# A change to a kernel

A Trainium2 kernel in raw Bass. Each change is traced through the code before it is run; then its result is given, and at the end why.

## The inputs

From the reference program:

~~~python
D_MODEL = 1024
BATCH = 1
SEQ = 1024
DEPTH = 2
DEC_BATCH = 8
DEC_SEQ = 4
PAST_LEN = 2048
PAGE_SIZE = 128
N_MIXERS = 2
N_MLA_LAYERS = (DEPTH + 1) // 2
N_RWKV_LAYERS = DEPTH // 2
N_META = 16
D_FF = 4 * D_MODEL
RMS_EPS = 1e-6
NEG_INF = -1e30
MLA_HEADS = 8
QK_NOPE = 128
QK_ROPE = 64
V_HEAD = 128
Q_LORA = 3 * D_MODEL // 8
KV_LORA = D_MODEL // 4
ROPE_THETA = 10000.0
ATTN_SCALE = (QK_NOPE + QK_ROPE) ** -0.5
Q_BLOCK = 128
RWKV_HEAD = 64
RWKV_HEADS = D_MODEL // RWKV_HEAD
DECAY_LORA = 64
AAA_LORA = 64
GATE_LORA = 128
GN_EPS = 64e-5
kernel_name = 'mla_rwkv7_hybrid_step'
~~~

The reference program's inputs, by name, type and shape:

~~~text
x_prompt: float32 [1, 1024, 1024]
x_sample: float32 [8, 4, 1024]
cache_kv_latent: float32 [1, 160, 128, 256]
cache_k_rope: float32 [1, 160, 128, 64]
state_wkv: float32 [1, 8, 16, 64, 64]
state_shift: float32 [1, 8, 1024]
page_table: int32 [8, 16]
meta_tokens: float32 [16, 1024]
norm_mix: float32 [2, 1024]
norm_ffn: float32 [2, 1024]
norm_final: float32 [1024]
mla_w_qkv_a: float32 [1, 1024, 704]
mla_q_a_norm: float32 [1, 384]
mla_kv_a_norm: float32 [1, 256]
mla_w_q_b: float32 [1, 384, 1536]
mla_w_kv_b: float32 [1, 256, 2048]
mla_w_o: float32 [1, 1024, 1024]
rwkv_mu: float32 [1, 6, 1024]
rwkv_w_r: float32 [1, 1024, 1024]
rwkv_w_k: float32 [1, 1024, 1024]
rwkv_w_v: float32 [1, 1024, 1024]
rwkv_w_o: float32 [1, 1024, 1024]
rwkv_decay_w0: float32 [1, 1024]
rwkv_decay_w1: float32 [1, 1024, 64]
rwkv_decay_w2: float32 [1, 64, 1024]
rwkv_a_w0: float32 [1, 1024]
rwkv_a_w1: float32 [1, 1024, 64]
rwkv_a_w2: float32 [1, 64, 1024]
rwkv_g_w1: float32 [1, 1024, 128]
rwkv_g_w2: float32 [1, 128, 1024]
rwkv_k_k: float32 [1, 1024]
rwkv_k_a: float32 [1, 1024]
rwkv_r_k: float32 [1, 16, 64]
rwkv_ln_w: float32 [1, 1024]
rwkv_ln_b: float32 [1, 1024]
ffn_w_up: float32 [2, 1024, 4096]
ffn_w_down: float32 [2, 4096, 1024]
~~~

## The kernel

This version passes the check below. Parts that the changes do not touch are left out, as marked.

~~~python
from contextlib import ExitStack
import concourse.bass as bass
from concourse import mybir
F32 = mybir.dt.float32
F32R = mybir.dt.float32r
I32 = mybir.dt.int32
ALU = mybir.AluOpType
ACT = mybir.ActivationFunctionType
AX = mybir.AxisListType.X
P = 128
D = 1024
KT = D // P
NMETA, SEQ = 16, 1024
NP = NMETA + SEQ
DB, DS = 8, 4
ND = DB * DS
T = NP + ND
PIECES = [(0, 384), (384, 384), (768, T - 768)]
# ... lines 19 to 33 left out
RH, RN = 16, 64
# ... lines 35 to 44 left out
R_MIX, R_FFN, R_FIN, R_MU, R_DW0, R_AW0, R_KK, R_KA, R_RK, R_QN, R_KVN, R_SHIFT = 0, 2, 4, 5, 11, 12, 13, 14, 15, 16, 17, 18
NROW = R_SHIFT + DB
def columns(*parts):
    at, out = 0, {}
# ... lines 49 to 55 left out
class Tally:
    def __init__(self, sem, n=0):
        self.sem, self.n, self.i, self.step, self.start = sem, n, None, 0, 0
    def enter(self, i, step):
        self.i, self.step, self.start = i, step, self.n
    def leave(self, reps, name="", ring=1):
        assert self.step % ring == 0
        assert self.n - self.start == self.step, f"{name} step is {self.n - self.start}"
        self.i, self.n = None, self.start + reps * self.step
    def value(self, back=0):
        v = self.n - back
        return v if self.i is None or not self.step else self.i * self.step + v
    def add(self, ins, by=1):
        ins.then_inc(self.sem, by)
        self.n += by
        return ins
    def expect(self, by=1):
        self.n += by
class Fill:
    def __init__(self, eng, banks, filled, drained):
        self.eng, self.banks, self.filled, self.drained = eng, banks, Tally(filled), drained
    def bank(self, free=False, ahead=0):
        n = self.filled.n + ahead
        if n >= len(self.banks) and not free:
            self.eng.wait_ge(self.drained, self.filled.value(len(self.banks) - 1 - ahead))
        return self.banks[n % len(self.banks)]
    def done(self, ins):
        self.filled.add(ins)
# ... lines 84 to 86 left out
    def __init__(self, sem, per=1):
        self.sem, self.per, self.tally = sem, per, None
    def wait(self, eng, chunk, n=None):
# ... lines 90 to 92 left out
        self.eng, self.banks, self.filled, self.drained = eng, banks, filled, Tally(drained)
    def bank(self):
        self.eng.wait_ge(self.filled, self.drained.value(-1))
        return self.banks[self.drained.n % len(self.banks)]
class Lane:
    def __init__(self, eng, order):
        self.eng, self.order, self.last = eng, Tally(order), None
    def do(self, ins, tally=None):
        self.last = self.order if tally is None else tally
        self.last.add(ins)
    def settle(self):
        self.eng.wait_ge(self.last.sem, self.last.value())
def program(nc, A, O):
    ctx = ExitStack()
    with ctx:
        def sb(name, shape, dt=F32):
            return ctx.enter_context(nc.sbuf_tensor(name, shape, dt))
        def sem(name):
            return ctx.enter_context(nc.semaphore(name))
# ... lines 112 to 115 left out
        hT = sb("hT", [P, KT, T])
        table = sb("table", [P, NTABLE])
        prm = sb("prm", [P, KT, NROW])
# ... lines 119 to 166 left out
        nT = c(KT, T)
# ... lines 168 to 227 left out
        lora = g(T)
        gate = g(T)
        DX = g(KT, T)
# ... lines 231 to 233 left out
        w_mu = g(KT, P)
        stage = [g(NT * 256) for _ in range(2)]
        w_wa = stage[1][:, 0:KT * P].rearrange("p (k n) -> p k n", k=KT)
        w_g = std[:, 0:KT * P].rearrange("p (k n) -> p k n", k=KT)
        shift_out = stage[1][0:9, KT * P:KT * P + D]
# ... lines 239 to 306 left out
        a_filled, a_drained = sem("a_filled"), sem("a_drained")
        v_filled, v_drained = sem("v_filled"), sem("v_drained")
        act_order, dve_order = sem("act_order"), sem("dve_order")
        mark = {}
        in_s, rows_s, zero_s = sem("tables_loaded"), sem("rows_loaded"), sem("zeroed")
        sq_s, norm_s = sem("squares_ready"), sem("normed_ready")
# ... lines 313 to 319 left out
        gather_s = sem("pages_gathered")
        wv_s, wo_s, narrow_s = sem("w_v_loaded"), sem("w_o_loaded"), sem("narrow_waits")
        up_s = [sem(f"w_up_loaded{i}") for i in range(2)]
        dn_s = [sem(f"w_down_loaded{i}") for i in range(2)]
# ... lines 324 to 330 stand in the diff
        whi_s, wlo_s = sem("w_mix_rounded"), sem("w_mix_split")
        wb_used, wl_s, stg_s = sem("w_mix_used"), sem("w_lora_loaded"), [sem(f"staged_stored{i}") for i in range(2)]
        rk_in, v_in, z_out = Beat(sem("r_k_loaded"), 32), [Beat(sem(f"v_loaded{i}"), 16) for i in range(2)], Beat(sem("z_stored"), 16)
        scaled_b, gn_b = Beat(sem("outputs_scaled")), Beat(sem("outputs_normed"))
# ... lines 335 to 355 left out
        h_d = nc.dram_tensor("hidden_scratch", (P, KT * T), F32).ap()
        def meet(eng, here):
            here.add(eng.drain())
            here.n += 4
            eng.wait_ge(meet_s, here.n)
        def arrive(eng, here):
            here.add(eng.drain())
# ... lines 363 to 365 left out
        def _(pe):
            here = Tally(meet_s)
            ra = Fill(pe, BA, a_filled, a_drained)
            rv = Fill(pe, BV, v_filled, v_drained)
# ... lines 370 to 376 left out
            def turn(out, src, rows):
                return pe.transpose(out, src, ident[0:rows, 0:rows])
# ... lines 379 to 393 left out
            def added(layer, out_product, between=None):
                for p in range(3):
# ... lines 396 to 399 left out
                    for k in range(KT):
                        if (p, k) == (2, KT - 1):
                            last = ra.bank()
# ... lines 403 to 409 left out
            def normed():
                norm_t.expect(3)
                pe.wait_ge(norm_s, norm_t.n)
# ... lines 413 to 426 left out
            def norm_piece(scratch, n, p):
                at, w = PIECES[p]
                sq_t.expect()
                pe.wait_ge(sq_s, sq_t.n)
                b = ra.bank()
                for k in range(n):
                    ins = mm(b[:, 0:w], ones, scratch[:, k, at:at + w], k == 0, k == n - 1)
                ra.done(ins)
# ... lines 435 to 454 left out
            for p in range(3):
                norm_t.expect()
                pe.wait_ge(norm_s, norm_t.n)
# ... lines 458 to 474 left out
            pe.wait_ge(norm_s, norm_t.n)
# ... lines 476 to 483 left out
            pe.wait_ge(norm_s, norm_t.n)
            meet(pe, here)
            with pe.Fori(0, H // 2) as i:
# ... lines 487 to 498 left out
                for hh in range(2):
# ... lines 500 to 519 left out
                    if hh == 1:
                        wkv_t.add(pe.drain())
# ... lines 522 to 598 left out
            def values(n, turned_at):
# ... lines 600 to 607 left out
                pe.drain().then_inc(page_used, 1)
# ... lines 609 to 662 left out
            def feed(layer, between):
# ... lines 664 to 669 left out
                def pair(par, between=None):
                    lo_t.expect()
                    pe.wait_ge(hi_s, lo_t.value())
                    for n, (at, w) in enumerate(PIECES):
                        pe.wait_ge(nlo_s, split_at + n + 1)
                        for k in range(2):
                            cols = slice(k * P, (k + 1) * P)
# ... lines 677 to 682 left out
                    for n, (at, w) in enumerate(PIECES):
                        pe.wait_ge(u_s, u_t.value(4 - 2 * n))
                        for k in range(KT):
                            cols = slice(k * P, (k + 1) * P)
# ... lines 687 to 704 left out
            def sums_of(scratch, p, ks, b):
                at, w = PIECES[p]
                sq_t.expect()
# ... lines 708 to 711 left out
            def norm_1(n, k):
                if (n, k) == (1, KT - 1):
                    mark["norm1"] = ra.filled.n
                    ra.done(sums_of(nT, 0, range(KT), ra.bank()))
                if (n, k) == (2, 3):
                    ra.done(sums_of(nT, 1, range(KT), ra.bank()))
            feed(0, norm_1)
            arrive(pe, here)
            last = ra.bank()
            sums_of(nT, 2, range(0, 4), last)
            ra.done(sums_of(nT, 2, range(4, KT), last))
            mark["normed1"] = norm_t.n
            norm_t.expect(3)
            wbu_t, xu_t = Tally(wb_used), Tally(xm_used)
            def through(tally):
                tally.add(pe.drain())
            def lora_sums(b, weights, acts, p, first, last):
                at, w = PIECES[p]
# ... lines 730 to 752 stand in the diff
                pair = [ra.bank(ahead=1), ra.bank(free=True)][::-1]
                ends = []
                for k in range(4):
                    for z in range(2):
                        rows, ct = slice(z * RN, (z + 1) * RN), 4 * half + k
                        ends.append(mm(pair[z][:, k * w:(k + 1) * w], w_lora[rows, ct * P:(ct + 1) * P], lc[rows, 0:w], True, True))
# ... lines 759 to 769 left out
            def key_scales(c, w):
                inv_b.wait(pe, c)
                pair = [rv.bank(ahead=1), rv.bank(free=True)][::-1]
                ends = []
                for k in range(4):
                    for z in range(2):
                        rows, ct = slice(z * RN, (z + 1) * RN), 4 * (k // 2) + 2 * z + k % 2
                        ends.append(mm(pair[z][:, k * w:(k + 1) * w], mix("head_rows")[rows, ct * P:(ct + 1) * P], kn_sum[rows, 0:w], True, True))
                for ins in ends[-2:]:
                    rv.done(ins)
            def big(m, token_major, between=None):
                for blk in range(4):
                    hi, lo = w_hi[blk % 2], w_lo[blk % 2]
                    pe.wait_ge(wlo_s, 4 * m + blk + 1)
                    for p, (at, w) in enumerate(PIECES):
                        if between is not None:
                            between(blk, p)
                        if blk == 0:
                            pe.wait_ge(xlo_s, 3 * m + p + 1)
                        if token_major:
                            for tiles in [(3 * p, 3 * p + 1), (3 * p + 2,)] if p < 2 else [(6, 7), (8,)]:
                                b = ra.bank()
                                for u, t in enumerate(tiles):
                                    rows = slice(t * P, t * P + (P if t < 8 else TAIL))
                                    out = b[0:rows.stop - rows.start, u * 256:(u + 1) * 256]
                                    for k in range(KT):
                                        mm(out, x_hi[:, k, rows], hi[:, k, :], k == 0, False)
                                        mm(out, x_hi[:, k, rows], lo[:, k, :], False, False)
                                        ins = mm(out, x_lo[:, k, rows], hi[:, k, :], False, k == KT - 1)
                                ra.done(ins)
                        else:
                            for m_ in range(2):
                                cols = slice(m_ * P, (m_ + 1) * P)
                                b = ra.bank()
                                for k in range(KT):
                                    mm(b[:, 0:w], hi[:, k, cols], x_hi[:, k, at:at + w], k == 0, False)
                                    mm(b[:, 0:w], hi[:, k, cols], x_lo[:, k, at:at + w], False, False)
                                    ins = mm(b[:, 0:w], lo[:, k, cols], x_hi[:, k, at:at + w], False, k == KT - 1)
                                ra.done(ins)
                        if blk == 3:
# ... lines 810 to 816 stand in the diff
                b = ra.bank()
                lora_sums(b, w_g, nT, p, True, False)
                ra.done(lora_sums(b, w_mu, DX, p, False, True))
            big(1, False)
            def first_chunk(blk, p):
                if (blk, p) == (1, 0):
# ... lines 823 to 825 left out
                if (blk, p) == (2, 0):
                    key_sums(0, P)
                if (blk, p) == (2, 2):
                    key_scales(0, P)
            big(2, True, first_chunk)
            meet(pe, here)
            mark["chunks_a"], mark["chunks_v"] = ra.filled.n, rv.filled.n
            def turn_b_k(c, w):
                bk_b.wait(pe, c)
                for src in (Bt, Kt):
                    for half in range(2):
                        b = ra.bank()
                        for k in range(4):
                            ins = turn(b[0:w, k * P:(k + 1) * P], src[:, 4 * half + k, 0:w], P)
# ... lines 840 to 843 left out
            def turn_bonus(w, summed_at):
                apart(a_drained, ra.filled.value(ra.filled.n - summed_at))
                b = ra.bank(free=ra.filled.n - summed_at <= 3)
                ra.done(turn(b[0:w, 0:P], bonus_rows[:, 0:w], P))
# ... lines 848 to 1061 left out
            def seen_by(ct, n):
                cols = both[ct // 4][:, (ct % 4) * 2 * w:(ct % 4 + 1) * 2 * w]
# ... lines 1064 to 1104 left out
            def change(n):
                b = rv.bank()
                for ct in range(8):
                    for z, rows in enumerate(halves_of):
                        cols = slice((2 * ct + z) * RN, (2 * ct + z + 1) * RN)
# ... lines 1110 to 1152 left out
            def final(n, k):
# ... lines 1154 to 1156 left out
                if group == 0:
                    pe.wait_ge(v_drained, mark["last_adds1"] + KT)
                if group == 1:
                    pe.wait_ge(v_drained, mark["last_adds1"] + 2 * KT)
# ... lines 1161 to 1166 left out
        def _(sp):
            here = Tally(meet_s)
            in_t, rows_t, wa_t, out_t = Tally(in_s), Tally(rows_s), Tally(wa_s), Tally(out_s)
            def load(dst, src, tally):
                tally.add(sp.dma_start(dst, src), 16)
# ... lines 1172 to 1214 left out
            def gather(first, n):
                with sp.Fori(0, n) as j:
# ... lines 1217 to 1220 left out
                    for dst, src in ((at[:, 0:KVL], src_l), (at[:, KVL:], src_r)):
                        sp.dma_start(dst, src).then_inc(gather_s, 16)
            sp.wait_ge(a_drained, mark["latents"] + NQ + 1)
# ... lines 1224 to 1232 left out
            sp.wait_ge(out_s, out_t.n)
# ... lines 1234 to 1250 left out
            w = A["mla_w_o"][0].rearrange("(k p) n -> p k n", p=P)
# ... lines 1252 to 1256 left out
            def feed_weights(layer):
                wu = A["ffn_w_up"][layer].rearrange("(k p) n -> p k n", p=P)
                wd = A["ffn_w_down"][layer].rearrange("(g k p) n -> p g k n", p=P, k=2)
# ... lines 1260 to 1275 left out
                with sp.Fori(0, NG // 2 - 1) as i:
                    for par in range(2):
                        up_t[par].enter(i, 16)
                        dn_t[par].enter(i, 16)
                        sp.wait_ge(lo_s, i * 4 + layer * 2 * NG + 2 * par + 2)
                        group((i + 1) * 2 + par, par)
# ... lines 1282 to 1301 stand in the diff
            def load_r_k(c):
                load(rc, r_d[bass.ds(c, 1)].rearrange("a p k t -> p (a k) t"), rk_t)
                load(kc, k_d[bass.ds(c, 1)].rearrange("a p k t -> p (a k) t"), rk_t)
            mixe_t, mixw_t = Tally(mixe_s), Tally(mixw_s)
# ... lines 1306 to 1311 stand in the diff
                        sp.wait_ge(stg_s[par], 4 * 64)
                    load_r_k(0)
                    load(w_lora[0:64, :], A["rwkv_decay_w2"][0], mixe_t)
                    load(w_lora[64:P, :], A["rwkv_a_w2"][0], mixe_t)
# ... lines 1316 to 1322 stand in the diff
            load_v(0, 0)
            bonus_b.wait(sp, 0)
            load_r_k(1)
            load_v(1, 1)
            load(w_gate, A["rwkv_g_w2"][0], mixw_t)
            load(lnw, A["rwkv_ln_w"][0].partition_broadcast(P), mixw_t)
            load(lnb, A["rwkv_ln_b"][0].partition_broadcast(P), mixw_t)
# ... lines 1330 to 1336 left out
            for dst, src in [(rc, r_d), (kc, k_d)]:
                load(dst[:, :, 0:TAIL], src[8, :, :, 0:TAIL], rk_t)
            z_b.wait(sp, 6)
            load(vt[0][0:TAIL, :], v_d[8, 0:TAIL, :], v_t[0])
            def load_state(n):
                src = A["state_wkv"][0, n].rearrange("(c z) v k -> z v c k", z=2)
                for z in range(2):
                    load(states[n][z * RN:(z + 1) * RN], src[z], st_t[n // 2])
            def by_sample(dst, first, rows):
                for n in range(DB):
                    at = 32 * (n % 4) + first
                    load(dst[n // 4][at:at + DS, :], rows[NMETA + DS * n:NMETA + DS * (n + 1), :], tok_t)
            tok_t, wo2_t, hid_t = Tally(tok_s), Tally(wo2_s), Tally(hid_s)
            w = A["rwkv_w_o"][0].rearrange("(k p) n -> p k n", p=P)
# ... lines 1351 to 1353 left out
            sp.wait_ge(v_drained, mark["tail_masked"])
# ... lines 1355 to 1362 left out
            sp.wait_ge(a_drained, mark["tail_seen"])
# ... lines 1364 to 1369 left out
            sp.wait_ge(a_drained, mark["tail_solved"])
# ... lines 1371 to 1378 left out
            sp.wait_ge(a_drained, mark["states_out"])
# ... lines 1380 to 1391 left out
            sp.wait_ge(out_s, out_t.n)
        @block.gpsimd
        def _(pool):
# ... lines 1395 to 1419 left out
            def store_block(n):
                par, blk, t = n % 2, n % 4, stg_t[n % 2]
                pool.wait_ge(a_drained, mark["blocks"][n])
                if n >= 8:
                    src = stage[par].rearrange("p (t n) -> p t n", n=256)
                    cols = slice(blk * 256, (blk + 1) * 256)
# ... lines 1426 to 1524 left out
            def store_state(dst, state, n):
                pool.wait_ge(a_drained, mark["state_turns"][n])
# ... lines 1527 to 1538 left out
        def _(act):
            here = Tally(meet_s)
            lane = Lane(act, act_order)
            ring = Drain(act, BA, a_filled, a_drained)
            sq_t, norm_t, max_t = Tally(sq_s), Tally(norm_s), Tally(max_s)
            def take(dst, rows, cols, view=None):
                b = ring.bank()[0:rows, 0:cols]
                lane.do(act.copy(dst, b if view is None else view(b)), ring.drained)
            def norm(src, scratch, n, adds=None):
                for i, (at, w) in enumerate(PIECES):
                    if adds is not None:
                        act.wait_ge(v_drained, adds + KT * (i + 1))
                    lane.do(act.activation(scratch[:, 0:n, at:at + w], src[:, 0:n, at:at + w], ACT.Square), sq_t)
                if norm_t.n:
                    act.wait_ge(norm_s, norm_t.n)
# ... lines 1554 to 1577 left out
            act.wait_ge(v_drained, 3)
# ... lines 1579 to 1581 left out
            act.wait_ge(v_drained, 7)
# ... lines 1583 to 1587 left out
            act.wait_ge(v_drained, 10)
# ... lines 1589 to 1592 left out
            act.wait_ge(v_drained, mark["down"] + 9)
# ... lines 1594 to 1596 left out
            act.wait_ge(norm_s, 3)
# ... lines 1598 to 1600 left out
            act.wait_ge(norm_s, 6)
# ... lines 1602 to 1611 left out
            with act.Fori(0, H // 2) as i:
                ring.drained.enter(i, 2 * (8 + ATT_A))
                exp_t.enter(i, 2 * NQ)
                for hh in range(2):
# ... lines 1616 to 1625 left out
                    def turn(n_):
                        q = Q_ORDER[n_]
                        for j in range(0, q + 1, 4):
                            n = min(4, q + 1 - j)
                            take(pT[n_ % 2][0:QT, j * QT:(j + n) * QT], QT, n * QT)
# ... lines 1631 to 1675 left out
            def feed(layer):
                adds, seen_n = mark[f"adds{layer}"], norm_t.n
                def squares_at(p, ks):
                    at, w = PIECES[p]
                    act.wait_ge(v_drained, adds + KT * p + ks.stop)
                    lane.do(act.activation(n32_at(layer, p)[:, ks, :], hT[:, ks, at:at + w], ACT.Square), sq_t)
                def round_piece(n):
                    at, w = PIECES[n]
                    act.wait_ge(norm_s, seen_n + n + 1)
# ... lines 1685 to 1706 left out
                act.wait_ge(norm_s, seen_n)
# ... lines 1708 to 1737 left out
                u_t.expect(4)
            feed(0)
            arrive(act, here)
            adds_at = mark["last_adds0"]
            def squares_at(p, ks):
                at, w = PIECES[p]
                act.wait_ge(v_drained, adds_at + KT * p + ks.stop)
                lane.do(act.activation(nT[:, ks, at:at + w], hT[:, ks, at:at + w], ACT.Square), sq_t)
            act.wait_ge(norm_s, norm_t.n)
            squares_at(0, slice(0, KT))
            squares_at(1, slice(0, KT))
            deviations_of(KT, 0)
            squares_at(2, slice(0, 4))
            squares_at(2, slice(4, KT))
            deviations_of(KT, 1)
            deviations_of(KT, 2)
            norm_t.expect(3)
            wb_t = [Tally(s) for s in wb_s]
            def round_weights(n):
                par = n % 2
                wb_t[par].expect(16)
                act.wait_ge(wb_s[par], wb_t[par].n)
                act.activation(w_hi[par][:, :, :], w_raw[par][:, :, :], ACT.Copy).then_inc(whi_s, 1)
            def round_mixed(m, p):
                at, w = PIECES[p]
# ... lines 1763 to 1778 stand in the diff
                for half in range(2):
                    for dst, row in ((sw, R_DW0), (rate, R_AW0)):
                        b = ring.bank()
                        for k in range(4):
                            ct = 4 * half + k
                            ins = act.activation(dst[:, ct, 0:w], b[:, k * w:(k + 1) * w], ACT.Sigmoid,
                                                 bias=prm[:, ct, row:row + 1])
                        lane.do(ins, ring.drained)
                        if half == 1:
                            signal(act.drain(), sw_b if dst is sw else rate_b)
            def lora_columns(c, w):
                signal(act.copy(lc[:, 0:w], lora[:, bass.ds(c * P, w)]), lc_b)
# ... lines 1791 to 1796 left out
            def decays(c, w, last=False):
                cum_b.wait(act, c)
                act.activation(pinc[:, :, 0:w], cum[:, :, 0:w], ACT.Exp, scale=-W_SCALE)
                if not last:
# ... lines 1801 to 1805 left out
            def diagonals(c, ma):
                m_b.wait(act, c)
                for i in range(4):
                    rows = slice(32 * i, 32 * i + 32)
                    act.copy(DD[rows, :].rearrange("p (h w) -> p h w", h=RH),
                             ma[rows, :].rearrange("p (h w) -> p h w", h=RH)[:, :, 32 * i:32 * i + 32])
                signal(act.drain(), diag_b)
            def diagonals_tail():
# ... lines 1814 to 1816 left out
                signal(act.drain(), diag_b)
            def spread_tail():
# ... lines 1819 to 1822 left out
                act.drain().then_inc(xt_tail_s, 1)
# ... lines 1824 to 1829 left out
            def bonus_factors(par, w):
                take(coef[par][0:w, 0:RH].rearrange("p (j g z) -> p g j z", j=2, g=4), w, P,
                     lambda b: b.rearrange("p (g n) -> p g n", g=4)[:, :, 0:4].rearrange("p g (j z) -> p g j z", j=2))
                signal(act.drain(), coef_b)
# ... lines 1834 to 1860 left out
            def take_w_64():
                b = ring.bank()
                lane.do(act.copy(XW6[64:P, :], b[64:P, :]), ring.drained)
            def take_x_64():
                b = ring.bank()
                lane.do(act.copy(heads(XT, P)[0:64, :, 64:P], heads(b[:, :], 64)[0:64, :, :]), ring.drained)
# ... lines 1867 to 1884 left out
            def z_to_store(c):
# ... lines 1886 to 1888 left out
                signal(act.drain(), zt_b)
            def chunk(c, par, finish=True, prepare=True, wn=P):
# ... lines 1891 to 1935 left out
                signal(act.drain(), y_b)
# ... lines 1937 to 1954 left out
            for n in range(12):
                m, blk, par = n // 4, n % 4, n % 2
# ... lines 1957 to 1961 left out
                for p, (at, w) in enumerate(PIECES):
# ... lines 1963 to 1970 left out
                        if n >= 1:
                            act.wait_ge(wb_used, n)
                        round_weights(n + 1)
# ... lines 1974 to 1979 stand in the diff
                    for at, w in PIECES:
                        b = ring.bank()
                        lane.do(act.activation(gate[:, at:at + w], b[:, 0:w], ACT.Sigmoid), ring.drained)
# ... lines 1983 to 2004 left out
            for dst in (P1_tail, SA_tail, Y[0]):
                for half in range(2):
                    take(dst[0:TAIL, half * 512:(half + 1) * 512], TAIL, 512)
            signal(act.drain(), y_b)
# ... lines 2009 to 2038 left out
        def _(dve):
            here = Tally(meet_s)
            lane = Lane(dve, dve_order)
            ring = Drain(dve, BV, v_filled, v_drained)
            norm_t = Tally(norm_s)
            def take(dst, rows, cols, view=None):
                b = ring.bank()[0:rows, 0:cols]
                lane.do(dve.tensor_copy(dst, b if view is None else view(b)), ring.drained)
            def norm_piece(src, dst, n, row, seen, at, w):
                seen.expect()
                dve.wait_ge(a_drained, seen.n)
                lane.do(dve.reciprocal(std[:, at:at + w], std[:, at:at + w]))
                lane.settle()
                for k in range(n):
                    ins = dve.scalar_tensor_tensor(out=dst[:, k, at:at + w], in0=src[:, k, at:at + w],
                                                   scalar=prm[:, k, row:row + 1], in1=std[:, at:at + w],
                                                   op0=ALU.mult, op1=ALU.mult)
                lane.do(ins, norm_t)
            def norm(src, dst, n, row, at_mark):
                seen = Tally(a_drained, at_mark)
                for at, w in PIECES:
                    norm_piece(src, dst, n, row, seen, at, w)
            def add_hidden(k, at, w):
                b = ring.bank()
                lane.do(dve.tensor_tensor(hT[:, k, at:at + w], hT[:, k, at:at + w], b[:, 0:w], ALU.add), ring.drained)
# ... lines 2064 to 2073 left out
            for p in range(3):
                norm_piece(hT, nT, KT, R_MIX, Tally(a_drained, mark["norm0"][p]), *PIECES[p])
# ... lines 2076 to 2095 left out
            for p in range(3):
                norm_piece(cq, cq, 3, R_QN, Tally(a_drained, mark["norm_q"][p]), *PIECES[p])
            meet(dve, here)
            max_t, prob_t, exp_t = Tally(max_s), Tally(prob_s), Tally(exp_s)
            with dve.Fori(0, H // 2) as i:
# ... lines 2101 to 2112 left out
                for hh in range(2):
                    for at, w in PIECES:
                        take(kn[hh][:, at:at + w], P, w)
                    def maxima(n_):
                        q, pr, st = Q_ORDER[n_], probs[n_ % 3], stat[0:QT, n_ % 3]
                        for j in range(0, q + 1, 4):
                            n = min(4, q + 1 - j)
                            b = ring.bank()
                            last = j + n == q + 1
# ... lines 2122 to 2197 left out
            def feed(layer):
# ... lines 2199 to 2201 left out
                def scaled(p):
                    at, w = PIECES[p]
                    dve.wait_ge(a_drained, mark[f"feed_norm{layer}"] + p + 1)
# ... lines 2205 to 2236 left out
                u_t.add(dve.drain(), 4)
                seen = Tally(a_drained, mark[f"feed{layer}"])
                def activations():
                    for at, w in PIECES:
                        for k in range(2):
                            r = relu[(seen.n - mark[f"feed{layer}"]) % 4][:, 0:w]
                            seen.expect()
                            dve.wait_ge(a_drained, seen.value())
# ... lines 2245 to 2250 left out
                with dve.Fori(0, NG // 2 - 1) as i:
                    ring.drained.enter(i, 48)
                    seen.enter(i, 12)
                    u_t.enter(i, 12)
                    lane.order.enter(i, 24)
# ... lines 2256 to 2261 left out
                    seen.leave(NG // 2 - 1)
                    u_t.leave(NG // 2 - 1)
                    lane.order.leave(NG // 2 - 1, "dve feed order")
# ... lines 2265 to 2273 left out
            seen = Tally(a_drained, mark["norm1"])
            for k in range(4):
                add_hidden(k, *PIECES[2])
            norm_piece(hT, nT, KT, R_MIX + 1, seen, *PIECES[0])
# ... lines 2278 to 2305 stand in the diff
                if m > 0:
                    dve.wait_ge(xm_used, 3 * m - 3 + p + 1)
                for k in range(KT):
                    ins = dve.scalar_tensor_tensor(out=x_mix[:, k, at:at + w], in0=DX[:, k, at:at + w], scalar=prm[:, k, R_MU + row:R_MU + row + 1],
                                                   in1=nT[:, k, at:at + w], op0=ALU.mult, op1=ALU.add)
                ins.then_inc(xm_s, 1)
            def split_mixed(m, p):
# ... lines 2313 to 2325 stand in the diff
                    dve.tensor_tensor(w_mu[:, :, :], w_g[:, :, :], prm[:, :, R_MU + 5:R_MU + 6].broadcast_to([P, KT, P]), ALU.mult).then_inc(mu_s, 1)
            def signal(ins, beat):
                lane.do(ins, beat.tally)
            def wide(row, w):
                return prm[:, :, row:row + 1].broadcast_to([P, 8, w])
# ... lines 2331 to 2334 left out
            def clamp(c, w):
                b = ring.bank()
                lane.do(dve.tensor_scalar(kn_sum[:, 0:w], b[:, 0:w], 1e-24, None, ALU.max), ring.drained)
                signal(dve.drain(), clamp_b)
            def sums(c, w, last=False):
                t = slice(0, w)
                sw_b.wait(dve, c)
                if last:
# ... lines 2343 to 2346 left out
                else:
# ... lines 2348 to 2351 left out
                    signal(dve.tensor_tensor(cum[:, :, t], cum[:, :, t], mid[:, 0:8].unsqueeze(2).broadcast_to([P, 8, w]),
# ... lines 2353 to 2385 left out
            def masked(dst, heads, table, n):
                for z in range(2):
                    b = ring.bank()
                    lane.do(dve.tensor_tensor(dst.rearrange("p (h z w) -> p h z w", h=heads, z=2)[:, :, z, :],
                                              b[:, 0:heads * n].rearrange("p (h w) -> p h w", h=heads),
                                              table.unsqueeze(1).broadcast_to([P, heads, n]), ALU.mult), ring.drained)
            def before_keys(c, ma):
                for d in range(2):
                    masked(ma[:, d * 1024:(d + 1) * 1024], 4, mix("below"), P)
                signal(dve.drain(), m_b)
            def masked_tail(dst, heads, table, n):
                for z in range(2):
                    b = ring.bank()
                    lane.do(dve.tensor_tensor(dst.rearrange("p (h z w) -> p h z w", h=heads, z=2)[:, :, z, :],
                                              b[0:TAIL, 0:heads * n].rearrange("p (h w) -> p h w", h=heads),
                                              table.unsqueeze(1).broadcast_to([TAIL, heads, n]), ALU.mult), ring.drained)
            def before_keys_tail():
                for d in range(2):
                    masked_tail(M_tail[:, d * 8 * TAIL:(d + 1) * 8 * TAIL], 4, mix("tail_below", TAIL), TAIL)
                signal(dve.drain(), m_b)
# ... lines 2406 to 2410 left out
            def level_16(d):
                b = ring.bank()
                lane.do(dve.tensor_tensor(heads(W4[:, 0:512], 64), heads(b[:, :], 64),
                                          mix("siblings_16").unsqueeze(1).broadcast_to([P, 8, 64]), ALU.mult), ring.drained)
# ... lines 2415 to 2495 left out
            def gated(c, w, out):
# ... lines 2497 to 2501 left out
                signal(dve.drain(), z_b)
# ... lines 2503 to 2507 left out
            def new_half(d):
# ... lines 2509 to 2511 left out
                lane.do(dve.tensor_tensor(new, b[:, :].rearrange("p (k w) -> p k w", k=4),
                                          halves.unsqueeze(1).broadcast_to([P, 4, P]), ALU.mult), ring.drained)
# ... lines 2514 to 2566 left out
            signal(dve.drain(), ka_b)
# ... lines 2568 to 2598 left out
            dve.drain().then_inc(s_done, 1)
# ... lines 2600 to 2608 left out
            def new_state(n):
                b = ring.bank()
                change = b[:, :].rearrange("p (k n) -> p k n", n=RN)
                if n == 0:
                    new, end = state_0, NMETA - 1
                    for z in range(2):
                        rows = slice(z * RN, (z + 1) * RN)
                        ins = dve.tensor_tensor(new[rows], change[rows], S[rows, :, z * RN:(z + 1) * RN], ALU.add)
                else:
                    new, end = states[n - 1], NMETA + DS * n - 1
# ... lines 2619 to 2621 left out
                lane.do(dve.tensor_tensor(new, new, pinc[:, :, end:end + 1].broadcast_to([P, 8, RN]), ALU.mult), sn_t)
            new_state(0)
            variances(8, TAIL)
            new_state(1)
            new_state(2)
            scale_outputs(8, TAIL, Y[0])
# ... lines 2628 to 2634 stand in the diff
                w = P if t < 8 else TAIL
                dve.wait_ge(fin_std, t + 1)
                lane.do(dve.reciprocal(fin[0:w, t, 4:5], fin[0:w, t, 3:4]))
                lane.settle()
                for half, (drained, banks) in enumerate(((a_drained, BA), (v_drained, BV))):
                    cols = slice(half * 512, (half + 1) * 512)
                    dve.scalar_tensor_tensor(out=yout[0:w, t, cols], in0=banks[(mark["tiles"][t][half] - 1) % 4][0:w, 0:512],
                                             scalar=fin[0:w, t, 4:5], in1=w_fin[0:w, cols], op0=ALU.mult, op1=ALU.mult).then_inc(drained, 1)
                dve.drain().then_inc(tile_out, 1)
# ... lines 2644 to 2649 left out
_INS = ["x_prompt", "x_sample", "cache_kv_latent", "cache_k_rope", "state_wkv", "state_shift", "page_table",
        "meta_tokens", "norm_mix", "norm_ffn", "norm_final", "mla_w_qkv_a", "mla_q_a_norm", "mla_kv_a_norm",
        "mla_w_q_b", "mla_w_kv_b", "mla_w_o", "rwkv_mu", "rwkv_w_r", "rwkv_w_k", "rwkv_w_v", "rwkv_w_o",
        "rwkv_decay_w0", "rwkv_decay_w1", "rwkv_decay_w2", "rwkv_a_w0", "rwkv_a_w1", "rwkv_a_w2", "rwkv_g_w1",
        "rwkv_g_w2", "rwkv_k_k", "rwkv_k_a", "rwkv_r_k", "rwkv_ln_w", "rwkv_ln_b", "ffn_w_up", "ffn_w_down"]
_OUTS = [("y_prompt", (1, SEQ, D)), ("y_sample", (DB, DS, D)), ("lat_p", (1, 1, NP, KVL)), ("rope_p", (1, 1, NP, ROPE)),
         ("lat_s", (1, DB, DS, KVL)), ("rope_s", (1, DB, DS, ROPE)), ("wkv_p", (1, 1, RH, RN, RN)),
         ("shift_p", (1, 1, D)), ("wkv_s", (1, DB, RH, RN, RN)), ("shift_s", (1, DB, D))]
def constants():
# ... lines 2659 to 2662 left out
        at, n = TABLE[name] if name in TABLE else MIXTAB[name]
# ... lines 2664 to 2666 left out
    row, col = p[:, None], p[None, :]
# ... lines 2668 to 2695 left out
    half = ROPE // 2
# ... lines 2697 to 2705 left out
    arrays, ins, outs = {}, {}, {}
# ... lines 2707 to 2711 left out
        ins[name] = nc.dram_tensor("in_" + name, a.shape, mybir.dt.from_np(a.dtype), kind="ExternalInput").ap()
# ... lines 2713 to 2717 left out
~~~

## The check

Each version is built for the chip and then run in the instruction-level simulator with its race detector on. The run must end, and the outputs must be finite and agree with the reference within bounds. A version can fail by a data race, a semaphore race, a deadlock, NaN or inf, wrong values, a read of memory that it has not written, or a refusal by the build. The simulator fills memory that was never written with NaN and refuses most reads of bytes that still belong to an earlier tile.

## Change 1, to the kernel above

~~~diff
--- before.py
+++ after.py
@@ -324,7 +324,7 @@
         u_s, hi_s, lo_s = sem("u_ready"), sem("weights_rounded"), sem("weights_split")
         nhi_s, nlo_s = sem("normed_rounded"), sem("normed_split")
         pages = ctx.enter_context(nc.sbuf_tensor("pages", [1, DB * NPG], I32))
-        hid_s = sem("hidden_stored")
+        hid_s, put_s = sem("hidden_loaded"), [sem(f"hidden_stored{p}") for p in range(3)]
         xm_s, xm_used = sem("mixed_ready"), sem("mixed_used")
         wb_s = [sem(f"w_mix_loaded{i}") for i in range(2)]
         dx_s, xhi_s, xlo_s, mu_s, lora_used = sem("differences"), sem("mixed_rounded"), sem("mixed_split"), sem("weights_by_mu"), sem("lora_weights_used")
@@ -730,23 +730,6 @@
                 for k in range(KT):
                     ins = mm(b[:, 0:w], weights[:, k, :], acts[:, k, at:at + w], first and k == 0, last and k == KT - 1)
                 return ins
-            pe.wait_ge(wl_s, 32)
-            three = []
-            for p in range(3):
-                pe.wait_ge(norm_s, mark["normed1"] + p + 1)
-                three.append(ra.bank(ahead=p))
-                lora_sums(three[p], w_wa, nT, p, True, False)
-            pe.wait_ge(mu_s, 1)
-            for p in range(3):
-                pe.wait_ge(dx_s, p + 1)
-                ra.done(lora_sums(three[p], w_mu, DX, p, False, True))
-            pe.drain().then_inc(lora_used, 1)
-            mark["shift"] = ra.filled.n
-            for half in range(2):
-                b = ra.bank()
-                for k in range(4):
-                    ins = turn(b[0:9, k * P:(k + 1) * P], nT[:, 4 * half + k, NP - 1:T:DS], P)
-                ra.done(ins)
             mark["blocks"] = []
             def rates(c, w, half):
                 lc_b.wait(pe, c)
@@ -810,7 +793,27 @@
                             through(xu_t)
                     through(wbu_t)
                     mark["blocks"].append(ra.filled.n)
-            big(0, False)
+            def low_rank(blk, p):
+                if (blk, p) != (1, 0):
+                    return
+                pe.wait_ge(wl_s, 32)
+                three = []
+                for p in range(3):
+                    pe.wait_ge(norm_s, mark["normed1"] + p + 1)
+                    three.append(ra.bank(ahead=p))
+                    lora_sums(three[p], w_wa, nT, p, True, False)
+                pe.wait_ge(mu_s, 1)
+                for p in range(3):
+                    pe.wait_ge(dx_s, p + 1)
+                    ra.done(lora_sums(three[p], w_mu, DX, p, False, True))
+                pe.drain().then_inc(lora_used, 1)
+                mark["shift"] = ra.filled.n
+                for half in range(2):
+                    b = ra.bank()
+                    for k in range(4):
+                        ins = turn(b[0:9, k * P:(k + 1) * P], nT[:, 4 * half + k, NP - 1:T:DS], P)
+                    ra.done(ins)
+            big(0, False, low_rank)
             pe.wait_ge(wl_s, 48)
             pe.wait_ge(mu_s, 2)
             for p in range(3):
@@ -1282,20 +1285,23 @@
                         up_t[par].leave(NG // 2 - 1, "up")
                         dn_t[par].leave(NG // 2 - 1, "down")
             feed_weights(0)
+            def store_hidden(p):
+                at, w = PIECES[p]
+                load(h_d.rearrange("p (k t) -> p k t", k=KT)[:, :, at:at + w], hT[:, :, at:at + w], Tally(put_s[p]))
+            for p in range(2):
+                sp.wait_ge(v_drained, mark["last_adds0"] + KT * (p + 1))
+                store_hidden(p)
             meet(sp, here)
-            load(h_d, hT[:, :, :].rearrange("p k t -> p (k t)"), Tally(hid_s))
             wl_t = Tally(wl_s)
-            for dst, name in [(w_wa[:, :, 0:64], "rwkv_decay_w1"), (w_wa[:, :, 64:P], "rwkv_a_w1")]:
-                load(dst, A[name][0].rearrange("(k p) n -> p k n", p=P), wl_t)
             wb_t = [Tally(s) for s in wb_s]
             def load_block(n):
                 wd = A[("rwkv_w_r", "rwkv_w_k", "rwkv_w_v")[n // 4]][0].rearrange("(k p) n -> p k n", p=P)
                 load(w_raw[n % 2], wd[:, :, n % 4 * 256:(n % 4 + 1) * 256], wb_t[n % 2])
             load_block(0)
+            store_hidden(2)
+            for dst, name in [(w_wa[:, :, 0:64], "rwkv_decay_w1"), (w_wa[:, :, 64:P], "rwkv_a_w1")]:
+                load(dst, A[name][0].rearrange("(k p) n -> p k n", p=P), wl_t)
             load_block(1)
-            sp.wait_ge(a_drained, mark["shift"] + 2)
-            load(O["shift_p"][0], shift_out[0:1, :], out_t)
-            load(O["shift_s"][0], shift_out[1:9, :], out_t)
             sp.wait_ge(norm_s, mark["normed1"] + 3)
             load(w_g, A["rwkv_g_w1"][0].rearrange("(k p) n -> p k n", p=P), wl_t)
             rk_t, v_t, st_t = Tally(rk_in.sem), [Tally(v.sem) for v in v_in], [Tally(t) for t in st_in]
@@ -1306,6 +1312,10 @@
             for n in range(2, 12):
                 sp.wait_ge(wb_used, n - 1)
                 load_block(n)
+                if n == 2:
+                    sp.wait_ge(a_drained, mark["shift"] + 2)
+                    load(O["shift_p"][0], shift_out[0:1, :], out_t)
+                    load(O["shift_s"][0], shift_out[1:9, :], out_t)
                 if n == 9:
                     sp.wait_ge(xm_s, 9)
                     for par in range(2):
@@ -1316,7 +1326,8 @@
                     load(mix_early, A["mixtable"][:, 0:NEARLY], mixe_t)
                     load(mix_late, A["mixtable"][:, NEARLY:NMIXTAB], mixe_t)
             sp.wait_ge(out_s, out_t.n)
-            sp.wait_ge(hid_s, 16)
+            for p in range(3):
+                sp.wait_ge(put_s[p], 16)
             meet(sp, here)
             def load_v(c, par):
                 load(vt[par], v_d[bass.ds(c, 1)].rearrange("a p d -> p (a d)"), v_t[par])
@@ -1763,16 +1774,16 @@
                 act.wait_ge(xm_s, 3 * m + p + 1)
                 act.activation(x_hi[:, :, at:at + w], x_mix[:, :, at:at + w], ACT.Copy).then_inc(xhi_s, 1)
             round_weights(0)
-            act.wait_ge(hid_s, 16)
-            round_mixed(0, 0)
-            round_mixed(0, 1)
-            for at, w in PIECES:
-                b = ring.bank()
-                act.activation(lora[0:64, at:at + w], b[0:64, 0:w], ACT.Tanh)
-                lane.do(act.copy(lora[64:P, at:at + w], b[64:P, 0:w]), ring.drained)
-            for half in range(2):
-                take(shift_out[:, half * 512:(half + 1) * 512], 9, 512)
-            round_mixed(0, 2)
+            for p in range(3):
+                act.wait_ge(put_s[p], 16)
+                round_mixed(0, p)
+            def low_rank_out():
+                for at, w in PIECES:
+                    b = ring.bank()
+                    act.activation(lora[0:64, at:at + w], b[0:64, 0:w], ACT.Tanh)
+                    lane.do(act.copy(lora[64:P, at:at + w], b[64:P, 0:w]), ring.drained)
+                for half in range(2):
+                    take(shift_out[:, half * 512:(half + 1) * 512], 9, 512)
             def signal(ins, beat):
                 ins.then_inc(beat.sem, 1)
             def both_rates(c, w):
@@ -1974,6 +1985,8 @@
                     first_chunk(n, p)
                     if blk == 3 and m < 2 and p > 0:
                         round_mixed(m + 1, p - 1)
+                if n == 0:
+                    low_rank_out()
                 if blk == 3 and m < 2:
                     round_mixed(m + 1, 2)
                 if n == 3:
@@ -2278,28 +2291,19 @@
             for k in range(4, KT):
                 add_hidden(k, *PIECES[2])
             arrive(dve, here)
-            for at, w in PIECES[1:]:
-                norm_piece(hT, nT, KT, R_MIX + 1, seen, at, w)
-            dve.wait_ge(wl_s, 32)
-            for half, row in ((0, 1), (1, 4)):
-                cols = slice(64 * half, 64 * half + 64)
-                ins = dve.tensor_tensor(w_mu[:, :, cols], w_wa[:, :, cols], prm[:, :, R_MU + row:R_MU + row + 1].broadcast_to([P, KT, 64]), ALU.mult)
-            ins.then_inc(mu_s, 1)
-            lane.settle()
-            for at, w in PIECES:
+            def ahead(p):
+                at, w = PIECES[p]
                 first = max(at, 1)
+                lane.settle()
                 ins = dve.tensor_tensor(DX[:, :, first:at + w], nT[:, :, first - 1:at + w - 1], nT[:, :, first:at + w], ALU.subtract)
-                if at == 0:
+                if p == 0:
                     ins = dve.tensor_scalar(DX[:, :, 0:1], nT[:, :, 0:1], -1.0, None, ALU.mult)
-                if at + w == T:
+                if p == 2:
                     lane.do(ins)
                     lane.settle()
                     ins = dve.tensor_tensor(DX[:, :, NP:T:DS], prm[:, :, R_SHIFT:NROW], nT[:, :, NP:T:DS], ALU.subtract)
                 ins.then_inc(dx_s, 1)
-            dve.drain().then_inc(dve_order, 1)
-            lane.order.expect()
-            lane.last = lane.order
-            lane.settle()
+                dve.wait_ge(dx_s, p + 1)
             def mixed(m, p):
                 at, w = PIECES[p]
                 row = (0, 2, 3)[m]
@@ -2313,13 +2317,30 @@
                 at, w = PIECES[p]
                 dve.wait_ge(xhi_s, 3 * m + p + 1)
                 dve.tensor_tensor(x_lo[:, :, at:at + w], x_mix[:, :, at:at + w], x_hi[:, :, at:at + w].bitcast(F32), ALU.subtract).then_inc(xlo_s, 1)
+            ahead(0)
+            mixed(0, 0)
+            norm_piece(hT, nT, KT, R_MIX + 1, seen, *PIECES[1])
+            split_mixed(0, 0)
+            ahead(1)
+            mixed(0, 1)
+            norm_piece(hT, nT, KT, R_MIX + 1, seen, *PIECES[2])
+            split_mixed(0, 1)
+            ahead(2)
+            mixed(0, 2)
+            split_mixed(0, 2)
+            dve.wait_ge(wl_s, 32)
+            for half, row in ((0, 1), (1, 4)):
+                cols = slice(64 * half, 64 * half + 64)
+                ins = dve.tensor_tensor(w_mu[:, :, cols], w_wa[:, :, cols], prm[:, :, R_MU + row:R_MU + row + 1].broadcast_to([P, KT, 64]), ALU.mult)
+            ins.then_inc(mu_s, 1)
             for m in range(3):
-                mixed(m, 0)
-                mixed(m, 1)
-                split_mixed(m, 0)
-                mixed(m, 2)
-                split_mixed(m, 1)
-                split_mixed(m, 2)
+                if m > 0:
+                    mixed(m, 0)
+                    mixed(m, 1)
+                    split_mixed(m, 0)
+                    mixed(m, 2)
+                    split_mixed(m, 1)
+                    split_mixed(m, 2)
                 if m == 0:
                     dve.wait_ge(lora_used, 1)
                     dve.wait_ge(wl_s, 48)
@@ -2628,7 +2649,7 @@
             for n in range(3, DB + 1):
                 new_state(n)
             gated(8, TAIL, Y[0])
-            dve.wait_ge(hid_s, 16 + 32)
+            dve.wait_ge(hid_s, 32)
             feed(1)
             dve.wait_ge(fin_w, 16)
             def tokens_out(t):
~~~

### Trace

1. The diff, hunk by hunk.
- Semaphores: `hid_s` keeps only the final loads, and `put_s[0..2]` is new for the three hidden stores.
- PE: the low-rank block (`wl_s`, `norm_s`, `mu_s`, `dx_s`, banks of `ra`, `lora_used`, `mark["shift"]`) leaves the head and becomes `low_rank`, called in `big(0, ...)` at (1, 0).
- SP: the hidden store is split into pieces, two of them before `meet`. The `w_wa` loads follow `load_block(0)`. The shift stores, with their wait on `a_drained`, move into the loop at n == 2, so they now follow the `w_g` load.
- SP: the later wait on `hid_s` becomes three on `put_s`.
- ACT: `round_mixed(0, p)` runs per `put_s[p]`, and `low_rank_out` is called after block 0.
- DVE: norm, `DX`, mix and split are interleaved by piece. `w_mu` is formed after them.
- DVE: the final wait becomes `hid_s` 32.

2. Hidden stores. SP waits `v_drained` at `mark["last_adds0"] + KT * (p + 1)`, so 8 adds for piece 0 and 16 for piece 1. Those are the adds into `hT` columns 0:384 and 384:768. Piece 2 is stored after `meet(sp, here)`, and DVE calls `arrive` after adding k 4..7 of piece 2. Each store has a fresh `Tally(put_s[p])`, one DMA per semaphore, so 16 means landed. ACT waits `put_s[p]` at 16 before `round_mixed(0, p)`. That function also waits `xm_s` at p + 1, which follows the DVE norm of the same columns. If `x_hi` shares bytes with `hT` by column (its definition is left out), each piece is released by both waits.

3. `hid_s` at the end. The store's 16 is gone from it. The old wait `16 + 32` and the new wait 32 differ by exactly that 16. `hid_t` starts at 0, as it did before, and it only counts.

4. DVE order. After `norm_piece` of piece 0, `lane.last` is `norm_t`. `ahead(0)` calls `lane.settle()`, so the `nT` writes are complete before `DX` reads them. `ahead(1)` reads `nT` from column 383, written by piece 0 and long complete; `ahead(2)` reads from 767, written by piece 1. Each `ahead` waits `dx_s` at p + 1, so `mixed(0, p)` reads finished `DX`. In piece 0 the increment is on the second instruction, the column-0 write, and the larger subtraction precedes it on the same FIFO engine. In piece 2 `lane.do(ins)` and `settle` separate the overlapping column writes. These orders hold.

5. Could the interleave deadlock? `split_mixed(0, 0)` waits `xhi_s` 1. ACT supplies it after `put_s[0]`, `xm_s` 1 and `round_weights(0)`, which needs `load_block(0)`; SP issues that load straight after `meet`. `norm_piece` of piece 2 comes after that split and waits `a_drained`, which ACT advances in `deviations_of(KT, 2)` before `round_weights(0)`. `mu_s` 1 follows `split_mixed(0, 2)` and needs `wl_s` 32 from SP loads issued without waiting on DVE's later work. No cycle here.

6. PE and ACT bank order. Block 0 of `big(0, ...)` makes 3 pieces × 2 = 6 fills. Then `low_rank` makes 3 fills with `bank(ahead=p)` (p = 0, 1, 2 of four banks) and 2 turns. ACT drains the 6 in iteration n = 0 and then runs `low_rank_out`, draining 3 and 2. The order agrees. `mark["blocks"][0]` is taken after 6 fills, before the low-rank ones.

7. `stage[1]`. `w_wa` is its columns 0:1024 and `shift_out` columns 1024:2048 of partitions 0:9. Block 1 is evacuated into a buffer of the same parity, after ACT drains `low_rank`, so `w_wa` has been read by PE by then. DVE's read of it precedes `mu_s` 1, which PE awaited. Whether ACT waits for the shift stores through `out_s` before n = 1 stands in left-out lines. If it does, there is no loop: SP reaches the stores after `wb_used` 1, raised at the end of PE's block 0, and after `a_drained` at `mark["shift"] + 2`, from `low_rank_out`.

8. `wl_s`. Its three loads are 16 each: `rwkv_decay_w1` and `rwkv_a_w1` into `w_wa`, and `rwkv_g_w1` into `w_g`. The consumers are PE and DVE with `wait_ge(wl_s, 32)`, and both later with 48. Can the third load post before the 32 waits are met?

9. Before the change, SP issued `load(w_g, ...)` after `sp.wait_ge(a_drained, mark["shift"] + 2)`. That drain follows PE's turns, which follow PE's `wait_ge(wl_s, 32)` and its wait on `mu_s` 1, itself behind DVE's `wait_ge(wl_s, 32)`. So both 32 waits had passed before the third load was issued.

10. After the change SP runs `load_block(0)`, `store_hidden(2)`, the two `w_wa` loads, `load_block(1)`, `sp.wait_ge(norm_s, mark["normed1"] + 3)`, then `load(w_g, ...)`. The wait on `a_drained` comes later, in the loop. The one wait in between is on `norm_s`, raised by DVE's `norm_piece(..., *PIECES[2])`. DVE comes to `dve.wait_ge(wl_s, 32)` only after that, behind `split_mixed(0, 1)`, `ahead(2)`, `mixed(0, 2)` and `split_mixed(0, 2)`; PE comes to its own behind block 0. Nothing makes SP know that `wl_s` has reached 32.

11. The values follow. With the three loads in flight together, 48 single increments are pending. For instance 16 from decay, 8 from `a_w1` and 8 from `w_g` also make 32, with half of `w_wa[:, :, 64:P]` still absent. The Trainium skill's DMA page says that two DMAs in flight sharing a semaphore can satisfy a wait before the earlier one lands, that HWDGE engines finish independently, and that completion is not FIFO per issuing engine. Being issued earlier on SP closes nothing. So the 32 wait of DVE can be met by different increments, and its following reads of `w_wa` are not ordered after the loads.

12. Does `w_g` into `std` collide otherwise? `norm_s` at +3 follows the last use of `std` by DVE's norms, and the 48 waits need all three loads. That part holds.

13. Weighing. The one fault found is on `wl_s`: the moved shift wait was what kept the third load behind the 32 waits. It is a missing order on every schedule, so a race detector should see it even where timing happens to deliver `w_wa` first. The unordered read of `w_wa` follows from it, and stale values would need unlucky timing. The forecast is a semaphore race at the waits for 32.

Verdict before the run: it fails with a semaphore race (chance of passing: 8 in 100).

### Result

The version failed with a semaphore race.

~~~text
SemaphoreRace: DVE (I-16309) waits for semaphore $176 w_lora_loaded >= 32, which can be met by SP (I-11753) (incremented it to 16), SP (I-11754) (incremented it to 32) and also by SP (I-11754) (incremented it to 32), SP (I-11757) (incremented it to 48): on hardware the wait may pass after either.
~~~

## Trying a fix

Step 10 found this fault. SP (I-11753) and (I-11754) are the `rwkv_decay_w1` and `rwkv_a_w1` loads reaching 16 and 32; SP (I-11757) is the `w_g` load reaching 48. Before it, SP must see `wl_s` at 32; that orders its increment after those counted by both the DVE and PE waits.

~~~diff
--- before.py
+++ after.py
@@ -1304,4 +1304,5 @@
             load_block(1)
             sp.wait_ge(norm_s, mark["normed1"] + 3)
+            sp.wait_ge(wl_s, 32)
             load(w_g, A["rwkv_g_w1"][0].rearrange("(k p) n -> p k n", p=P), wl_t)
             rk_t, v_t, st_t = Tally(rk_in.sem), [Tally(v.sem) for v in v_in], [Tally(t) for t in st_in]
~~~

SP's wait at 32 sees only the two `w_wa` loads pending, so it is exact, and the third load then follows both counted increments. Those loads depend on nothing later in SP, so no cycle arises, and the waits for 48 keep their count. The remaining risk is a second fault in left-out lines: how `x_hi` and `x_lo` share memory under the new piecewise order, or how ACT guards `shift_out` in `stage[1]` before block 1. Chance of passing: 77 in 100.

The patched version passed the check.

The pass confirms that the race on `wl_s` is gone and that no other fault shows in the check; the patched version was not run on a chip. The patch cures the fault by a real order. It gives up the overlap of the `w_g` load with the landing of the two `w_wa` loads; a semaphore of its own for `w_g` would keep that. The memory sharing and the `out_s` guard in the forecast were guesses at left-out lines.

## Why change 1 failed

The rule that decides the case: for a wait for at least a count, an increment that the wait did not count, but that could meet it in place of a counted one, must be ordered after the wait, or after the increments that it counted. The DMA page of the Trainium skill gives the ground, that two DMAs in flight on one semaphore can fill a count before the earlier one has landed. Before the change, the first order protected these lines. A chip could read part of `w_wa` stale.

The trace in hindsight. The verdict's forecast was right. Steps 8 to 11 decided it, and for DVE's wait they hold; the example 16 + 8 + 8 = 32 recounts correctly.

Step 4 is false on one point: after `norm_piece` of piece 0, DVE runs `add_hidden` for k 4 to 7 of piece 2, so at `ahead(0)` `lane.last` is `ring.drained` and not `norm_t`. That `settle` waits for the last add, which follows the norm on the same FIFO engine; the patched version keeps these lines and passes, so the order that the step concludes stands.

Step 7 rested on left-out lines for the `out_s` wait, and step 2 on the unseen definition of `x_hi`. The patched version keeps every part of the change, so for the checker it settles those doubts and the deadlock question of step 5. The message names DVE's wait only; PE's wait for 32 is not named.

To carry over. When a wait is moved past a DMA that raises a shared semaphore, check whether that wait was what kept the DMA behind earlier waits for a lower count on the same semaphore.
